# A change to a kernel

A Trainium2 kernel in raw Bass. Each change is traced through the code before it is run; then its result is given, and at the end why.

## The inputs

From the reference program:

~~~python
D_MODEL = 1024
BATCH = 1
SEQ = 512
DEPTH = 1
N_HEADS_A = 8
HEAD_DIM_A = 64
N_IDX_HEADS = 16
IDX_DIM = 64
TOPK_MAX = 256
N_HEADS_B = 8
QK_NOPE_DIM = 64
QK_ROPE_DIM = 32
V_DIM_B = 64
Q_LORA = 384
KV_LORA = 256
D_MIX = N_HEADS_A * HEAD_DIM_A + N_HEADS_B * V_DIM_B
D_FF = 2816
ROPE_THETA = 10000.0
EPS = 1e-6
Q_BLOCK = 128
PROJ_SIZES = (
    N_HEADS_A * HEAD_DIM_A,
    HEAD_DIM_A,
    HEAD_DIM_A,
    N_IDX_HEADS * IDX_DIM,
    IDX_DIM,
    N_IDX_HEADS,
    Q_LORA,
    KV_LORA,
    QK_ROPE_DIM,
)
D_PROJ = sum(PROJ_SIZES)
CTX_LEN = 256
GRID_W = 64
D_CONV = 1024
CONV_W = 3
N_Q_HEADS = 8
N_KV_HEADS = 2
HEAD_DIM = 128
GROUP = N_Q_HEADS // N_KV_HEADS
N_MOD = 9
Q_W = N_Q_HEADS * HEAD_DIM
KV_W = N_KV_HEADS * HEAD_DIM
PIECE_WIDTHS = (D_CONV, D_CONV, D_CONV, Q_W, KV_W, KV_W, 2 * D_MODEL)
D_IN = int(sum(PIECE_WIDTHS))
SPLITS = tuple(int(s) for s in np.cumsum(PIECE_WIDTHS)[:-1])
_drawn_inputs = setup_inputs
def setup_inputs(seed=0):
    out = dict(first_inputs(seed))
    for name, value in second_inputs(seed + 1).items():
        if name != "x":
            out[name + "_2"] = value
    return out
def setup_inputs(seed=0):
    import zlib
    import numpy as np
    out = dict(_drawn_inputs(seed))
    spreads = {}
    factors = {'g_q_lat': 5.279,
     'g_kv_lat': 3.717,
     'ctx_2': 8.0,
     'c_ctx_2': 3.475,
     'b_mod_2': 2.702,
     'norm1_g_2': 3.57,
     'norm3_g_2': 3.589,
     'q_norm_g_2': 8.0,
     'k_norm_g_2': 8.0}
    for name, (base, spread) in spreads.items():
        noise = np.random.default_rng([zlib.crc32(name.encode()), seed]).standard_normal(out[name].shape)
        drawn = base * np.exp(spread * noise) if base else spread * noise
        out[name] = __import__('jax').numpy.asarray(drawn.astype(out[name].dtype))
    for name, factor in factors.items():
        out[name] = (out[name] * factor).astype(out[name].dtype)
    return out
~~~

## The kernel

This version passes the check below. Parts that the changes do not touch are left out, as marked.

~~~python
import concourse.bass as bass
from concourse import mybir
from contextlib import ExitStack
P = 128
F32 = mybir.dt.float32
F32R = mybir.dt.float32r
ACT = mybir.ActivationFunctionType
ALU = mybir.AluOpType
AX = mybir.AxisListType
ds = bass.ds
T, TC, D, DFF = 512, 256, 1024, 2816
KD = D // P
# ... lines 13 to 18 left out
NT = T // P
HA, HB = 8, 8
HC, KVC, TK = 8, 2, T + TC
IDX_HEADS, TOPK = 16, 128
# ... lines 23 to 36 left out
        self.sem, self.n, self.turn = sem, 0, 0
# ... lines 38 to 43 left out
def build(nc, inp, out):
    ctx = ExitStack()
    with ctx:
        def sb(name, shape, dt=F32, st=ctx):
            return st.enter_context(nc.sbuf_tensor(name, shape, dt))
        def sem(name):
            return ctx.enter_context(nc.semaphore(name))
        X = sb("X", [P, KD, T])
        NH = sb("NH", [P, KD, T + TC], F32R)
        NL = sb("NL", [P, KD, T + TC], F32R)
# ... lines 54 to 56 left out
        ident, ones = sb("ident", [P, P]), sb("ones", [P, P])
        vecs = sb("vecs", [P, NVEC])
        eps, warm = sb("eps", [P, 1]), sb("warm", [P, 1])
        SA = sb("SA", [P, 2, T + TC])
        VA = sb("VA", [P, 2, T + TC])
        RB = sb("RB", [P, T])
        CV2 = sb("CV2", [P, KD, 2])
        MOD = sb("MOD", [P, NMOD * KD, 2])
# ... lines 65 to 70 stand in the diff
        CX = sb("CX", [P, KD, TC], F32, ff)
        MW = [sb(f"MW{s}", [P, KD, P], F32, ff) for s in range(2)]
        CXIN = sb("CXIN", [P, KD, TC], F32, ff)
        ff.close()
        ld = ExitStack()
        XIN = sb("XIN", [P, T // P, D], F32, ld)
# ... lines 77 to 81 left out
        VAP = sb("VAP", [P, NT, 2, P], F32, a1)
        BIAS = sb("BIAS", [P, NT - 1, T], F32, a1)
        CM = sb("CM", [P, T], F32, a1)
# ... lines 85 to 87 left out
        early = ExitStack()
# ... lines 89 to 92 left out
        WI = sb("WI", [P, NT, IDX_HEADS], F32, early)
# ... lines 94 to 105 left out
        MH, ML = sb("MH", [P, KD, T], F32R, mix), sb("ML", [P, KD, T], F32R, mix)
# ... lines 107 to 114 left out
        PS = ctx.enter_context(nc.psum_tensor("PS", [P, 8 * 512], F32))
        B = [PS[:, i * 512:(i + 1) * 512] for i in range(8)]
        G, U, CG, CU = (B[0], B[2]), (B[1], B[3]), (B[4], B[6]), (B[5], B[7])
        w_loaded = [sem(f"w_loaded{s}") for s in range(2)]
        w_hi, w_lo = sem("w_hi"), sem("w_lo")
        pe_done = sem("pe_done")
        psum_free = sem("psum_free")
        h_split = sem("h_split")
# ... lines 123 to 128 stand in the diff
        x_loaded = [sem(f"x_loaded{t}") for t in range(NT)]
        c_loaded, v_loaded = sem("c_loaded"), sem("v_loaded")
        tp_done, tp_out = sem("tp_done"), sem("tp_out")
        rope_y, rope_mm, rope_out = sem("rope_y"), sem("rope_mm"), sem("rope_out")
        lat_out = sem("lat_out")
        a_loaded = sem("a_loaded")
        ix_mm, ix_relu, ix_acc = sem("ix_mm"), sem("ix_relu"), sem("ix_acc")
        v_zero, v_mm, v_out = sem("v_zero"), sem("v_mm"), sem("v_out")
        pj_mm, pj_k, pj_y, pj_sw, pj_out = (sem(f"pj_{c}") for c in ("mm", "k", "y", "sw", "out"))
        at_s, at_m, at_e, at_r, at_t, at_c = (sem(f"at_{c}") for c in "smertc")
        at_v, at_h, at_o, at_d = sem("at_v"), sem("at_h"), sem("at_o"), sem("at_d")
        conv_s = sem("conv_s")
        y_split, y_part = sem("y_split"), sem("y_part")
# ... lines 142 to 159 left out
        def loaded(b0, u, i=0):
            return i * 32 + 16 * sum(dmas[(b0 + u) % 2:b0 + u + 1:2])
        ffn1 = plan_ffn()
        w_in_b = [plan(1, 4 if j == 4 else 1 if j == 9 else 2) for j in range(10)][0]
        v_b, pj_b = plan(1), plan(2, 3)
        wo_b = plan(KD // 2)
        ffn2 = plan_ffn()
        ffn3 = plan_ffn()
        conv_b, bg_b, gc_b, ga_b = plan(KD), plan(KD // 2), plan(KD), plan(KD // 2)
        q_b, k_b, v2_b = plan(HC // 2), plan(1), plan(1)
        ba_b, wo2_b = plan(KD // 2), plan(KD // 2)
        ffn4 = plan_ffn()
        NB = len(dmas)
        NF = DFF // P
        G0 = {"ffn1": 0, "ffn2": NF, "ffn3": 2 * NF, "conv": 3 * NF, "gc": 3 * NF + KD, "ffn4": 3 * NF + 2 * KD}
        H0 = {"ffn1": 0, "ffn2": NF, "ffn3": 2 * NF, "ffn4": 3 * NF}
        M0 = {"ffn1": 0, "wo": NF + 12, "ffn2": NF + 12 + KD // 2}
        assert M0["ffn2"] + NF + 12 == NMOD * KD
        WARM = 24
        NCTX = 5 * KD
        MACC = RB[:, :].rearrange("p (t v c) -> p t v c", t=2, v=2)
        def vectors(m0):
            return 2 if m0 < NCTX else 1
        def mod(i, k, v):
            return MOD[:, ds(k + i * KD, 1), v:v + 1].rearrange("p a b -> p (a b)")
# ... lines 185 to 192 stand in the diff
                with eng.Fori(0, (n - lead) // 2) as i:
                    for u in range(lead, lead + 2):
                        yield i * 2 + (b0 + u), i * 2 + u, (b0 + u) % 2, i * 32 + loaded(b0, u + 1)
        def after(b, n):
            return None if isinstance(b, int) and b + n < 1 else b + n
        def wait(eng, s, value):
            if value is not None:
                eng.wait_ge(s, value)
        norms = []
        class Norm:
            def __init__(self, src, n, tok, gain, dst=None, shift=None, ready=None, early=False):
                self.src, self.n, self.tok, self.gain, self.dst, self.shift = src, n, tok, gain, dst, shift
                self.ready = ready
                self.base, self.no = sum(m.n for m in norms), len(norms)
# ... lines 207 to 215 stand in the diff
            return X[:, k, :]
        def n_dst(k):
            return NH[:, k, 0:T], NL[:, k, 0:T]
        def items_of(n):
            found = []
            for half, t in enumerate(W_IN_TILES[2 * n:2 * n + 2]):
# ... lines 222 to 254 left out
        def p_slot2(u):
            return (VA, SA)[u % 4 // 2][:, u % 2, :]
        def stat(t, u):
            return t[:, u % 4:u % 4 + 1]
# ... lines 259 to 273 stand in the diff
        def ctx_in(t):
            return CXIN[:, t * 4:t * 4 + 4, :]
        def c_dst(k):
            return NH[:, k, T:T + TC], NL[:, k, T:T + TC]
        def modulated(which, src, tok, dst, ready, early=False):
            i, v = MODULATED[which][1] - 1, MODULATED[which][2]
            return Norm(src, KD, tok, lambda k: GS[:, which, k:k + 1], dst,
                        shift=lambda k: MOD[:, i * KD + k, v:v + 1], ready=ready, early=early)
        norm_c1 = modulated(1, c_src, TC, c_dst, lambda k: (ctx_out, 2 * TC // P))
# ... lines 283 to 289 stand in the diff
        HN += [(k_b, 1, j, TC, "k_norm", KT[:, j, 0:TC]) for j in range(KVC)]
        def hn_of(b):
            return [i for i, h in enumerate(HN) if h[0] == b]
# ... lines 293 to 299 left out
        def _(sp):
            sp.dma_start(ident[:, :], inp["ident"]).then_inc(c_loaded, 16)
# ... lines 302 to 316 left out
            def gate_up(b0, n, wg, cg, wu, cu, m0=None):
                for b, j, s, _ in stage(sp, b0, n):
                    wait(sp, w_lo, after(b, -1))
                    raw = RAW[s][:, :].rearrange("p (h k c) -> p h k c", h=2, k=KD)
                    sp.dma_start(raw[:, 0], weights(wg, 0, KD, j * P + cg, P)).then_inc(w_loaded[s], 16)
                    sp.dma_start(raw[:, 1], weights(wu, 0, KD, j * P + cu, P)).then_inc(w_loaded[s], 16)
                    mods(b0, j, s, m0)
            def pairs(b0, n, w, k0, kn, c0, straight=False, m0=None):
                for b, j, s, _ in stage(sp, b0, n, straight):
                    wait(sp, w_lo, after(b, -1))
                    raw = RAW[s][:, 0:kn * 2 * P].rearrange("p (k c) -> p k c", k=kn)
                    h = kn // 2
                    sp.dma_start(raw[:, 0:h], weights(w, k0, h, j * (2 * P) + c0, 2 * P)).then_inc(w_loaded[s], 16)
                    sp.dma_start(raw[:, h:kn], weights(w, k0 + h, kn - h, j * (2 * P) + c0, 2 * P))\
                        .then_inc(w_loaded[s], 16)
                    mods(b0, j, s, m0)
            def ffn(stages, wg, cg, wu, cu, wd, last=False, m0=None):
                k0 = 0
                for c, (kn, (bg, bd)) in enumerate(zip(CHUNKS, stages)):
                    gate_up(bg, kn, wg, cg + k0 * P, wu, cu + k0 * P, m0)
                    m1 = None if m0 is None else m0 + kn
                    pairs(bd, KD // 2, wd, k0, kn, 0, last and c == 2, m1)
                    m0 = None if m0 is None else m1 + KD // 2
                    k0 += kn
# ... lines 341 to 396 left out
            sp.wait_ge(out_s, 16 * NT)
        @block.tensor
        def _(pe):
            def transposes(src_of, no, first_waits):
                for t in range(32):
                    if first_waits and t % KD == 0:
                        pe.wait_ge(first_waits[t // KD], 16)
                    if t >= 4:
                        pe.wait_ge(tp_out, no * 32 + t - 3)
                    pe.transpose(B[t % 4][:, 0:P], src_of(t), ident[:, :]).then_inc(tp_done, 1)
# ... lines 407 to 422 stand in the diff
            def begin(b):
                pe.wait_ge(w_lo, b + 1)
                wait(pe, psum_free, after(b, -1))
            def tile(outs, wt, xs, kn, ready=None):
                for k in range(kn):
                    if ready is not None:
                        pe.wait_ge(ready[0], ready[1] + k + 1)
                    wh, wl = wt(k)
                    for o, (xh, xl) in zip(outs, xs):
                        pe.matmul(o, wh, xh(k), start=k == 0, stop=False)
                        pe.matmul(o, wh, xl(k), start=False, stop=False)
                    for o, (xh, xl) in zip(outs, xs):
                        last = pe.matmul(o, wl, xh(k), start=False, stop=k == kn - 1)
                return last
            def tiles(outs, wt, xs, kn, ready=None):
                for k in range(kn):
                    if ready is not None:
                        pe.wait_ge(ready[0], ready[1] + k + 1)
                    for half in range(2):
                        wh, wl = wt(half, k)
                        for o, (xh, xl) in zip(outs[half], xs):
                            pe.matmul(o, wh, xh(k), start=k == 0, stop=False)
                            pe.matmul(o, wh, xl(k), start=False, stop=False)
                        for o, (xh, xl) in zip(outs[half], xs):
                            last = pe.matmul(o, wl, xh(k), start=False, stop=k == kn - 1)
                return last
            def part(h, l, a, b):
                return (lambda k: h[:, k, a:b]), (lambda k: l[:, k, a:b])
# ... lines 451 to 459 left out
            def gate_up(b0, n, xs, banks, ready, m0=None, xu=None, ready_u=None):
                for b, j, s, _ in stage(pe, b0, n):
                    begin(b)
                    def wt(half, k):
                        c = (half * KD + k) * P
                        return WH[s][:, c:c + P], WL[s][:, c:c + P]
                    if xu:
                        tile(banks[0][s], lambda k: wt(0, k), xs, KD, ready)
                        last = tile(banks[1][s], lambda k: wt(1, k), xu, KD, ready_u)
                    else:
                        last = tiles((banks[0][s], banks[1][s]), wt, xs, KD, ready)
                    last.then_inc(pe_done, 1)
                    mods(b0, j, s, m0)
            def pairs(b0, n, xs, banks, kn, ready=None, straight=False, m0=None):
                for b, j, s, _ in stage(pe, b0, n, straight):
                    begin(b)
# ... lines 476 to 482 stand in the diff
            xcb = [[[G[s][:, :], CG[s][:, 0:TC]] for s in range(2)], [[U[s][:, :], CU[s][:, 0:TC]] for s in range(2)]]
            XS = [part(NH, NL, 0, T)]
            XCS = XS + [part(NH, NL, T, T + TC)]
            HS = [part(HH, HL, 0, T)]
            HCS = HS + [part(HH, HL, T, T + TC)]
            def ffn(stages, m, h0, xs, hs, banks, last=False, m0=None):
# ... lines 489 to 495 stand in the diff
            pe.wait_ge(c2_s, 2)
            transposes(lambda t: XIN[:, t // KD, (t % KD) * P:(t % KD + 1) * P], 0, x_loaded)
            norm(norm1, None)
            ffn(ffn1, norm1, H0["ffn1"], XS, HS, xb, m0=M0["ffn1"])
            norm(norm_mix, w_in_b)
            def items(n):
                for i, (kind, half, _) in enumerate(ITEMS[n], ITEM0[n]):
                    y = COPY0[n] + COPIED[n].index(half)
                    src = SA[:, y % 2, 0:T]
# ... lines 505 to 517 left out
            for n in range(10):
# ... lines 519 to 521 left out
                def wt(half, k):
                    c = (half * KD + k) * P
                    return WH[s][:, c:c + P], WL[s][:, c:c + P]
# ... lines 525 to 631 left out
            for u in range(-AHEAD, len(UNITS)):
# ... lines 633 to 636 left out
                if u >= 0:
                    turn(u)
# ... lines 639 to 645 stand in the diff
            pe.wait_ge(ctx_loaded, 16 * (TC // P))
            for n in range(2 * TC // P):
                for f in range(4):
                    o = (n % 2) * 4 + f
                    last = pe.transpose(B[n][:, f * P:(f + 1) * P], ctx_in(n // 2)[:, o // 2, (o % 2) * P:(o % 2 + 1) * P],
                                        ident[:, :])
                last.then_inc(ctx_tp, 1)
            pe.wait_ge(norm_rms, norm_final.no + 1)
            norm(norm_c1, None)
            pe.wait_ge(norm_rms, norm_c1.no + 1)
            norm(norm_x1, None)
            ffn(ffn3, norm_x1, H0["ffn3"], XCS, HCS, xcb)
            norm(norm_x2, conv_b)
            pe.wait_ge(norm_rms, norm_x2.no + 1)
            norm(norm_c2, None)
            gate_up(conv_b, KD, XS, xb, (norm_lo, norm_x2.low))
            pairs(bg_b, KD // 2, XS, xb, KD)
            gate_up(gc_b, KD, XS, xb, None, xu=[part(YH, YL, 0, T)], ready_u=(y_split, 0))
            pairs(ga_b, KD // 2, XS, xb, KD)
            def head_sums(b):
                for i in hn_of(b):
                    tok = HN[i][3]
# ... lines 668 to 681 left out
            for n in range(HC // 2 + 1):
# ... lines 683 to 691 left out
                for half in range(2):
                    def wt(k):
                        c = (k * 2 + half) * P
                        return WH[s][:, c:c + P], WL[s][:, c:c + P]
# ... lines 696 to 751 left out
            for u in range(-AHEAD, len(UNITS2)):
                if u + AHEAD < len(UNITS2):
                    scores2(u + AHEAD)
                if u >= 0:
                    turn2(u)
                    if u % 4 == 3:
# ... lines 758 to 764 stand in the diff
            pe.wait_ge(norm_x, norm_out.base + KD)
            transposes(lambda t: X[:, t % KD, (t // KD) * P:(t // KD + 1) * P], 1, None)
        @block.scalar
        def _(act):
            def split(s, at, b):
                act.wait_ge(w_loaded[1 - s], at)
                wait(act, pe_done, after(b, 0))
                act.activation(WH[1 - s][:, :], RAW[1 - s][:, :], ACT.Copy).then_inc(w_hi, 1)
            def norm_roots(m):
                act.activation(warm[:, :], eps[:, :], ACT.Sqrt)
                for k in range(m.n):
                    act.wait_ge(*m.ready(k))
                    if m.early and k >= 3:
                        act.wait_ge(norm_acc, m.acc + k - 2)
                    if not m.early and k >= 2:
# ... lines 780 to 786 stand in the diff
                    for k in range(m.n):
                        act.wait_ge(norm_x, m.base + k + 1)
                        if m.shift:
                            ins = act.activation(m.dst(k)[0], VA[:, k % 2, 0:m.tok], ACT.Identity, bias=m.shift(k))
# ... lines 791 to 802 stand in the diff
                        act.activation(SA[:, s, T:tok], CG[s][:, 0:tok - T], func)
                    act.activation(SA[:, s, 0:T], G[s][:, :], func).then_inc(gate_done, 1)
            def only_split(b0, n, straight=False):
# ... lines 806 to 814 stand in the diff
            act.wait_ge(c2_s, 2)
            act.wait_ge(v_loaded, 16)
            for v, name in enumerate(("c", "c_ctx")):
# ... lines 818 to 828 stand in the diff
                    if i >= 2:
                        done = [ITEM0[m] + len([x for x in ITEMS[m] if x[1] <= h]) for m in range(10) for h in COPIED[m]]
                        act.wait_ge(rope_mm, done[i - 2])
                    act.activation(SA[:, i % 2, 0:T], (G, U)[half][b % 2][:, :], ACT.Copy).then_inc(rope_y, 1)
# ... lines 833 to 835 left out
            for q in range(1, NT):
                for h in range(IDX_HEADS):
# ... lines 838 to 840 left out
                    act.activation(SA[:, n % 2, 0:(q + 1) * P], B[n % 2][:, 0:(q + 1) * P], ACT.Relu).then_inc(ix_relu, 1)
# ... lines 842 to 870 left out
            def heads(g):
# ... lines 872 to 874 left out
                act.activation(o, i, ACT.Copy).then_inc(at_h, 1)
            for u in range(-AHEAD, len(UNITS)):
# ... lines 877 to 882 left out
                if u >= 0:
                    if u % PER_GROUP == 0 and u:
                        heads(u // PER_GROUP - 1)
# ... lines 886 to 892 stand in the diff
                act.wait_ge(ctx_tp, n + 1)
                act.activation(CX[:, (n % 2) * 4:(n % 2) * 4 + 4, (n // 2) * P:(n // 2 + 1) * P],
# ... lines 895 to 907 stand in the diff
                    norm_high(norm_c2)
            gate_up(gc_b, KD, T, func=ACT.Sigmoid)
            for b, j, s, at in stage(act, ga_b, KD // 2):
                split(s, at, b)
                act.wait_ge(pe_done, b + 1)
# ... lines 913 to 916 left out
            for b in range(q_b, k_b + 1):
                split(b % 2, loaded(b, 1), b)
                act.wait_ge(pe_done, b + 1)
# ... lines 920 to 931 left out
            def exp2(u):
# ... lines 933 to 935 left out
                act.activation(p_slot2(u), PS[:, (u % 2) * 1024:(u % 2) * 1024 + TK], ACT.Exp,
                               bias=stat(NM, u), scale=float(P) ** -0.5, accum_out=stat(DEN, u)).then_inc(at2_e, 1)
            def turned2(u):
                n = u // 4
                for x in range(2):
# ... lines 941 to 943 left out
                    act.activation(PT2[:, 3 * x:3 * x + 3, u % 4, :],
                                   B[4 + (2 * u + x) % 3][:, 0:3 * P].rearrange("p (t q) -> p t q", q=P),
                                   ACT.Copy).then_inc(at2_c, 1)
            def heads2(n):
                act.wait_ge(at2_v, n + 1)
                g, q = n // NT, n % NT
                act.activation(NH[:, g * 4:g * 4 + 4, q * P:(q + 1) * P],
                               B[7][:, :].rearrange("p (h q) -> p h q", h=4), ACT.Copy).then_inc(at2_h, 1)
# ... lines 952 to 956 left out
                        heads2(u // 4 - 1)
                    turned2(u)
# ... lines 959 to 965 stand in the diff
        def _(dve):
            own = Count(dve_s)
            def split(s, b):
                dve.wait_ge(w_hi, b + 2)
                dve.tensor_tensor(WL[1 - s][:, :], RAW[1 - s][:, :], WH[1 - s][:, :].bitcast(F32),
                                  ALU.subtract).then_inc(w_lo, 1)
# ... lines 972 to 977 stand in the diff
                    if m.shift:
                        ins = dve.scalar_tensor_tensor(out=l, in0=VA[:, k % 2, 0:m.tok], scalar=m.shift(k),
                                                       in1=h.bitcast(F32), op0=ALU.add, op1=ALU.subtract)
                    else:
                        ins = dve.tensor_tensor(l, VA[:, k % 2, 0:m.tok], h.bitcast(F32), ALU.subtract)
                    ins.then_inc(norm_lo, 1)
                for k in range(m.n):
# ... lines 985 to 991 stand in the diff
                if m.dst:
                    low(m.n - 1)
            def mods(b0, j, s, m0):
                if m0 is None:
# ... lines 996 to 998 left out
                for k in range(KD):
                    if k:
                        dve.wait_ge(mod_s, j * KD + (KD * m0 + k))
                    for v in range(vectors(m0)):
                        o = MACC[:, t, v, :]
                        if k:
                            last = dve.scalar_tensor_tensor(out=o, in0=MW[t][:, k, :], scalar=CV2[:, k, v:v + 1],
# ... lines 1006 to 1016 left out
            def gate_up(b0, n, tok, g0, h0, m0=None):
                for b, j, s, at in stage(dve, b0, n):
                    mods(b0, j, s, m0)
                    split(s, b)
                    dve.wait_ge(gate_done, j + (g0 + 1))
                    wait(dve, h_split, after(j + h0, -1))
                    if tok > T:
                        dve.tensor_tensor(VA[:, s, T:tok], SA[:, s, T:tok], CU[s][:, 0:tok - T], ALU.mult)
                    dve.tensor_tensor(VA[:, s, 0:T], SA[:, s, 0:T], U[s][:, :], ALU.mult).then_inc(psum_free, 1)
                    mods_out(b0, j, s, m0)
            def down(b0, tok, by, by_ctx, straight=False, m0=None):
                for b, j, s, at in stage(dve, b0, KD // 2, straight):
# ... lines 1029 to 1037 stand in the diff
                                                     scalar=by_ctx(j * 2 + half), in1=o, op0=ALU.mult, op1=ALU.add)
# ... lines 1039 to 1044 stand in the diff
                g0, h0, m0 = G0[name], H0[name], M0.get(name)
# ... lines 1046 to 1052 stand in the diff
                for t in range(32):
                    dve.wait_ge(tp_done, no * 32 + t + 1)
                    dve.tensor_copy(dst_of(t), B[t % 4][:, 0:P]).then_inc(tp_out, 1)
            dve.memset(ones[:, :], 1.0).then_inc(c2_s, 1)
            dve.wait_ge(c2_s, 1)
            dve.memset(eps[:, :], EPS).then_inc(c2_s, 1)
# ... lines 1059 to 1061 left out
            dve.tensor_tensor(WL[0][:, :], RAW[0][:, :], WH[0][:, :].bitcast(F32), ALU.subtract).then_inc(w_lo, 1)
# ... lines 1063 to 1068 left out
            for n in range(10):
# ... lines 1070 to 1086 left out
                for i, (kind, half, dst) in enumerate(ITEMS[n], ITEM0[n]):
# ... lines 1088 to 1091 left out
                    if kind == "wi":
                        ins = dve.tensor_scalar(WI[:, :, :], turned[:, :, 96:96 + IDX_HEADS],
                                                float(IDX_HEADS * 64) ** -0.5, None, ALU.mult)
                    elif kind == "va":
                        dve.tensor_copy(VAP[:, :, 0, 0:64], turned[:, :, 64:128])
                        ins = dve.tensor_copy(VAP[:, :, 1, 64:128], turned[:, :, 64:128])
                    else:
# ... lines 1099 to 1103 left out
                        ins = dve.tensor_tensor(d, a, RB[r, :], ALU.add)
# ... lines 1105 to 1159 left out
            def masked(u):
# ... lines 1161 to 1165 left out
                bias = CM[:, (NT - 1 - q) * P:T] if kind == "b" or q == 0 else BIAS[:, q - 1, 0:keys]
# ... lines 1167 to 1184 left out
            for u in range(-AHEAD, len(UNITS)):
# ... lines 1186 to 1197 left out
                if n is not None:
                    negated(u + AHEAD, n)
                if u >= 0:
# ... lines 1201 to 1207 stand in the diff
            c = VEC["b_mod"][0]
            for v, n in enumerate((NMOD * KD, NCTX)):
                own.settle(dve, dve.tensor_tensor(MOD[:, 0:n, v], MOD[:, 0:n, v], vecs[:, c:c + n], ALU.add))
            for n, (name, i, v) in enumerate(MODULATED):
# ... lines 1212 to 1224 left out
            for b, j, s, at in stage(dve, conv_b, KD):
# ... lines 1226 to 1228 left out
                dve.tensor_tensor(VA[:, s, 1:T + 1], SA[:, s, 0:T], U[s][:, :], ALU.mult).then_inc(psum_free, 1)
                dve.wait_ge(psum_free, b + 1)
                o = M[:, ds(j, 1), :].rearrange("p a t -> p (a t)")
                for tap in range(3):
                    w = vecs[:, ds(j + (VEC["conv"][0] + tap * KD), 1)]
                    src = VA[:, s, tap:tap + T]
                    if tap == 0:
                        dve.tensor_scalar(o, src, w, None, ALU.mult).then_inc(conv_s, 1)
                    else:
                        dve.wait_ge(conv_s, j * 3 + (tap + 1))
                        dve.scalar_tensor_tensor(out=o, in0=src, scalar=w, in1=o, op0=ALU.mult, op1=ALU.add)\
                            .then_inc(conv_s, 1)
            dve.wait_ge(conv_s, 3 * KD + 1)
            for b, j, s, at in stage(dve, bg_b, KD // 2, True):
                split(s, b)
                if j == 0:
                    norm(norm_c2)
                    dve.wait_ge(norm_lo, norm_c2.low + KD)
                dve.wait_ge(pe_done, b + 1)
                if j:
                    dve.wait_ge(y_split, 2 * j)
                for half in range(2):
                    last = dve.tensor_tensor(VA[:, half, 0:T], (G, U)[half][s][:, :], M[:, 2 * j + half, :], ALU.mult)
                last.then_inc(psum_free, 1)
            dve.wait_ge(psum_free, gc_b)
            for b, j, s, at in stage(dve, gc_b, KD):
                split(s, b)
                dve.wait_ge(gate_done, j + (G0["gc"] + 1))
                dve.wait_ge(pe_done, b + 1)
                dve.tensor_tensor(M[:, ds(j, 1), :].rearrange("p a t -> p (a t)"), SA[:, s, 0:T], U[s][:, :],
                                  ALU.mult).then_inc(psum_free, 1)
# ... lines 1260 to 1320 left out
            for b, j, s, at in stage(dve, ba_b, KD // 2, True):
                split(s, b)
                dve.wait_ge(pe_done, b + 1)
                if j:
                    dve.wait_ge(y_split, KD + 2 * j)
                for half in range(2):
                    own.inc(dve.tensor_tensor(VA[:, half, 0:T], (G, U)[half][s][:, :], GA[:, 2 * j + half, :], ALU.mult))
                for half in range(2):
# ... lines 1329 to 1335 stand in the diff
            transposed(1, lambda t: XIN[:, t // KD, (t % KD) * P:(t % KD + 1) * P])
        @block.gpsimd
        def _(pool):
            def hidden(b0, n, tok, g0):
                for b, j, s, _ in stage(pool, b0, n):
                    pool.wait_ge(psum_free, b + 1)
                    h = HH[:, ds(j, 1), 0:tok].rearrange("p a t -> p (a t)")
                    l = HL[:, ds(j, 1), 0:tok].rearrange("p a t -> p (a t)")
                    pool.tensor_copy(h, VA[:, s, 0:tok]).then_inc(pool_s, 1)
                    pool.wait_ge(pool_s, j + (g0 + 1))
                    pool.tensor_tensor(l, VA[:, s, 0:tok], h.bitcast(F32), ALU.subtract).then_inc(h_split, 1)
            def ffn(stages, tok, g0):
                for kn, (bg, bd) in zip(CHUNKS, stages):
                    hidden(bg, kn, tok, g0)
                    g0 += kn
# ... lines 1351 to 1359 left out
            def norm(m):
                for k in range(1, m.n - 2):
                    pool.wait_ge(norm_sq, m.base + k + 1)
                    if k > 1:
                        pool.wait_ge(norm_acc, m.acc + k - 1)
                    pool.tensor_tensor(squares(m, 0), squares(m, 0), squares(m, k), ALU.add).then_inc(norm_acc, 1)
# ... lines 1366 to 1438 left out
~~~

## The check

Each version is built for the chip and then run in the instruction-level simulator with its race detector on. The run must end, and the outputs must be finite and agree with the reference within bounds. A version can fail by a data race, a semaphore race, a deadlock, NaN or inf, wrong values, a read of memory that it has not written, or a refusal by the build. The simulator fills memory that was never written with NaN and refuses most reads of bytes that still belong to an earlier tile.

## Change 1, to the kernel above

~~~diff
--- before.py
+++ after.py
@@ -65,6 +65,7 @@
         NM, DEN = sb("NM", [P, 4]), sb("DEN", [P, 4])
         GS = sb("GS", [P, 5, KD])
         HG = sb("HG", [P, 3, KD])
+        RT = sb("RT", [P, 2 * NT])
         ff = ExitStack()
         HH = sb("HH", [P, HMAX, T + TC], F32R, ff)
         HL = sb("HL", [P, HMAX, T + TC], F32R, ff)
@@ -123,6 +124,8 @@
         gate_done = sem("gate_done")
         norm_sq, norm_mm, norm_rms = sem("norm_sq"), sem("norm_mm"), sem("norm_rms")
         norm_x, norm_hi, norm_lo, norm_acc = sem("norm_x"), sem("norm_hi"), sem("norm_lo"), sem("norm_acc")
+        norm_dg, norm_bc = sem("norm_dg"), sem("norm_bc")
+        half_mm, half_x = sem("half_mm"), sem("half_x")
         mod_loaded = [sem(f"mod_loaded{s}") for s in range(2)]
         mod_s = sem("mod_s")
         mod_done, mod_out = sem("mod_done"), sem("mod_out")
@@ -185,8 +188,8 @@
         MODULATED = (("norm1", 1, 0), ("norm1", 1, 1), ("norm2", 4, 0), ("norm2", 4, 1), ("norm3", 7, 0))
         HALVED = ((2, 0), (2, 1), (8, 0))
         block = ctx.enter_context(nc.Block())
-        def stage(eng, b0, n, straight=False):
-            lead = n if straight else 2 if b0 == 0 else 0
+        def stage(eng, b0, n, straight=False, lead=0):
+            lead = n if straight else 2 if b0 == 0 else lead
             for j in range(lead):
                 yield b0 + j, j, (b0 + j) % 2, (loaded(b0, j + 1) if b0 + j + 1 < len(dmas) else None)
             if lead < n:
@@ -207,9 +210,16 @@
                 self.early, self.sums = early, 3 if early else n
                 self.mm, self.acc = sum(m.sums for m in norms), sum(m.n - 3 for m in norms if m.early)
                 self.low = sum(m.n for m in norms if m.dst)
+                self.cols = tok // P
+                self.dg = sum(m.cols for m in norms)
                 norms.append(self)
         def roots(m):
-            return RB[:, 0:T] if m.tok == T else SA[:, 0, T:T + TC]
+            return RT[:, 0:NT] if m.tok == T else RT[:, NT:NT + TC // P]
+        def diagonal(m, t):
+            d = RB[:, 0:T] if m.tok == T else SA[:, 0, T:T + TC]
+            return d[:, t * P:(t + 1) * P]
+        def norm_bank(m):
+            return B[5] if m.tok < T or m is norm_kv else B[7]
         def squares(m, k):
             return VA[:, 0, 0:m.tok] if m.early and k == 0 else SA[:, k % 2, 0:m.tok]
         def x_src(k):
@@ -259,15 +269,20 @@
         norm1 = Norm(x_src, KD, T, lambda k: vec("g_ffn1", k), n_dst, ready=lambda k: (tp_out, 25 + k))
         def pj_bank(i):
             return B[(6, 5)[i % 2]][0:96, :]
+        TAILS = [ffn1[-1][1] + KD // 2 - 1, wo_b + KD // 2 - 1, ffn2[-1][1] + KD // 2 - 1, ffn3[-1][1] + KD // 2 - 1,
+                 wo2_b + KD // 2 - 1, ffn4[-1][1] + KD // 2 - 1]
+        def pairs_ready(b0):
+            return lambda k: ((half_x, TAILS.index(b0 + KD // 2 - 1) + 1) if k == KD - 2
+                              else (psum_free, b0 + k // 2 + 1))
         def stream_ready(stages):
-            return lambda k: (psum_free, stages[-1][1] + k // 2 + 1)
+            return pairs_ready(stages[-1][1])
         norm_mix = Norm(x_src, KD, T, lambda k: vec("g_mix", k), n_dst, ready=stream_ready(ffn1), early=True)
         norm_q = Norm(lambda k: CQ[:, k, :], 3, T, lambda k: vec("g_q_lat", k), n_dst,
                       ready=lambda k: (lat_out, k + 1))
         norm_kv = Norm(lambda k: CQ[:, 3 + k, :], 2, T, lambda k: vec("g_kv_lat", k), lambda k: n_dst((3, 7)[k]),
                        ready=lambda k: (lat_out, k + 4))
         norm2 = Norm(x_src, KD, T, lambda k: vec("g_ffn2", k), n_dst,
-                     ready=lambda k: (psum_free, wo_b + k // 2 + 1), early=True)
+                     ready=pairs_ready(wo_b), early=True)
         norm_final = Norm(x_src, KD, T, lambda k: vec("g_final", k), None, ready=stream_ready(ffn2), early=True)
         def c_src(k):
             return CX[:, k, :]
@@ -283,7 +298,7 @@
         norm_x1 = modulated(0, x_src, T, n_dst, lambda k: (norm_x, norm_final.base + k + 1))
         norm_x2 = modulated(2, x_src, T, n_dst, stream_ready(ffn3), True)
         norm_c2 = modulated(3, c_src, TC, c_dst, stream_ready(ffn3))
-        norm_x3 = modulated(4, x_src, T, n_dst, lambda k: (psum_free, wo2_b + k // 2 + 1), True)
+        norm_x3 = modulated(4, x_src, T, n_dst, pairs_ready(wo2_b), True)
         norm_out = Norm(x_src, KD, T, lambda k: vec("final", k), None, ready=stream_ready(ffn4), early=True)
         HN = [(q_b + j // 2, 0, j % 2, T, "q_norm", QT[:, j, :]) for j in range(HC)]
         HN += [(k_b, 0, j, T, "k_norm", KT[:, j, TC:TK]) for j in range(KVC)]
@@ -407,16 +422,26 @@
             def norm(m, banks_free):
                 if m is norm_x2:
                     pe.wait_ge(psum_free, banks_free)
-                for k in ((0, m.n - 2, m.n - 1) if m.early else range(m.n)):
+                sums = (0, m.n - 2, m.n - 1) if m.early else range(m.n)
+                for i, k in enumerate(sums):
                     if m.early and k == 0:
                         pe.wait_ge(norm_acc, m.acc + m.n - 3)
                     else:
                         pe.wait_ge(norm_sq, m.base + k + 1)
-                    pe.matmul(B[7][:, 0:m.tok], ones[:, :], squares(m, k),
-                              start=k == 0, stop=k == m.n - 1).then_inc(norm_mm, 1)
+                    for t in range(m.cols):
+                        last = pe.matmul(norm_bank(m)[:, t:t + 1], squares(m, k)[:, t * P:(t + 1) * P], ones[:, 0:1],
+                                         start=i == 0 and t == 0, stop=k == m.n - 1, skip_group_check=True)
+                    last.then_inc(norm_mm, 1)
                 wait(pe, psum_free, banks_free)
-                if m.dst and m.tok == T and m.n == KD:
-                    busy(WARM)
+                warm_up = m.dst and m.tok == T and m.n == KD
+                if warm_up:
+                    busy(WARM // 3)
+                for t in range(m.cols):
+                    pe.wait_ge(norm_dg, m.dg + t + 1)
+                    pe.matmul(norm_bank(m)[:, t * P:(t + 1) * P], ones[:, :], diagonal(m, t), start=True, stop=True)\
+                        .then_inc(norm_bc, 1)
+                if warm_up:
+                    busy(WARM // 2)
             def busy(n):
                 for _ in range(n):
                     pe.matmul(B[6][:, 0:P], ident[:, :], ones[:, :], start=True, stop=True)
@@ -476,7 +501,11 @@
                     def wt(half, k):
                         c = (k * 2 + half) * P
                         return WH[s][:, c:c + P], WL[s][:, c:c + P]
-                    last = tiles((banks[0][s], banks[1][s]), wt, xs, kn, ready)
+                    if isinstance(b, int) and b in TAILS:
+                        tile(banks[0][s], lambda k: wt(0, k), xs, kn, ready).then_inc(half_mm, 1)
+                        last = tile(banks[1][s], lambda k: wt(1, k), xs, kn)
+                    else:
+                        last = tiles((banks[0][s], banks[1][s]), wt, xs, kn, ready)
                     last.then_inc(pe_done, 1)
                     mods(b0, j, s, m0)
             xb = [[[G[s][:, :]] for s in range(2)], [[U[s][:, :]] for s in range(2)]]
@@ -489,7 +518,7 @@
                 for c, (kn, (bg, bd)) in enumerate(zip(CHUNKS, stages)):
                     gate_up(bg, kn, xs, banks, (norm_lo, m.low) if c == 0 else None, m0)
                     m1 = None if m0 is None else m0 + kn
-                    pairs(bd, KD // 2, hs, banks, kn, (h_split, h0), last and c == 2, m1)
+                    pairs(bd, KD // 2, hs, banks, kn, (h_split, h0), c == 2, m1)
                     m0 = None if m0 is None else m1 + KD // 2
                     h0 += kn
             pe.wait_ge(c_loaded, 16)
@@ -639,7 +668,7 @@
                     if u % PER_GROUP == PER_GROUP - 1:
                         heads(u // PER_GROUP)
             pe.wait_ge(at_o, NG)
-            pairs(wo_b, KD // 2, XS, xb, KD, m0=M0["wo"])
+            pairs(wo_b, KD // 2, XS, xb, KD, straight=True, m0=M0["wo"])
             norm(norm2, ffn2[0][0])
             ffn(ffn2, norm2, H0["ffn2"], XS, HS, xb, m0=M0["ffn2"])
             norm(norm_final, ffn3[0][0])
@@ -758,7 +787,7 @@
                         heads2(u // 4)
             pe.wait_ge(at2_o, KVC * NT)
             pairs(ba_b, KD // 2, XS, xb, KD)
-            pairs(wo2_b, KD // 2, [part(MH, ML, 0, T)], xb, KD, (y_split, KD))
+            pairs(wo2_b, KD // 2, [part(MH, ML, 0, T)], xb, KD, (y_split, KD), straight=True)
             norm(norm_x3, ffn4[0][0])
             ffn(ffn4, norm_x3, H0["ffn4"], XS, HS, xb, True)
             norm(norm_out, NB)
@@ -780,7 +809,7 @@
                         act.wait_ge(norm_mm, m.mm + k - 1)
                     act.activation(squares(m, k), m.src(k), ACT.Square).then_inc(norm_sq, 1)
                 act.wait_ge(norm_mm, m.mm + m.sums)
-                act.activation(roots(m), B[7][:, 0:m.tok], ACT.Sqrt, bias=eps[:, :],
+                act.activation(roots(m), norm_bank(m)[:, 0:m.cols], ACT.Sqrt, bias=eps[:, :],
                                scale=1.0 / (m.n * P)).then_inc(norm_rms, 1)
             def norm_high(m):
                 if m.dst:
@@ -791,12 +820,15 @@
                         else:
                             ins = act.activation(m.dst(k)[0], VA[:, k % 2, 0:m.tok], ACT.Copy)
                         ins.then_inc(norm_hi, 1)
-            def norm(m):
+            def norm(m, ahead=None):
                 norm_roots(m)
+                if ahead is not None:
+                    split(ahead % 2, loaded(ahead, 1), ahead)
                 norm_high(m)
-            def gate_up(b0, n, tok, func=ACT.Silu):
-                for b, j, s, at in stage(act, b0, n):
-                    split(s, at, b)
+            def gate_up(b0, n, tok, func=ACT.Silu, ahead=False):
+                for b, j, s, at in stage(act, b0, n, lead=2 if ahead else 0):
+                    if not (ahead and isinstance(j, int) and j == 0):
+                        split(s, at, b)
                     act.wait_ge(pe_done, b + 1)
                     wait(act, psum_free, after(b, -1))
                     if tok > T:
@@ -806,9 +838,9 @@
                 for b, j, s, at in stage(act, b0, n, straight):
                     if at is not None:
                         split(s, at, b)
-            def ffn(stages, tok, last=False):
+            def ffn(stages, tok, last=False, ahead=True):
                 for c, (kn, (bg, bd)) in enumerate(zip(CHUNKS, stages)):
-                    gate_up(bg, kn, tok)
+                    gate_up(bg, kn, tok, ahead=ahead and c == 0)
                     only_split(bd, KD // 2, last and c == 2)
             act.wait_ge(w_loaded[0], loaded(0, 0))
             act.activation(WH[0][:, :], RAW[0][:, :], ACT.Copy).then_inc(w_hi, 1)
@@ -818,11 +850,12 @@
                 last = act.activation(CV2[:, :, v], vecs[:, VEC[name][0]:VEC[name][0] + KD], ACT.Silu)
             last.then_inc(act_s, 1)
             norm(norm1)
-            ffn(ffn1, T)
-            norm(norm_mix)
+            ffn(ffn1, T, ahead=False)
+            norm(norm_mix, w_in_b)
             for n in range(10):
                 b = w_in_b + n
-                split(b % 2, loaded(b, 1), b)
+                if n:
+                    split(b % 2, loaded(b, 1), b)
                 for i, half in enumerate(COPIED[n], COPY0[n]):
                     if i == COPY0[n]:
                         act.wait_ge(pe_done, b + 1)
@@ -886,7 +919,7 @@
                     turned(u)
             heads(NG - 1)
             only_split(wo_b, KD // 2)
-            norm(norm2)
+            norm(norm2, ffn2[0][0])
             ffn(ffn2, T)
             norm(norm_final)
             for n in range(2 * TC // P):
@@ -895,13 +928,16 @@
                                B[n][:, :].rearrange("p (f c) -> p f c", f=4), ACT.Copy).then_inc(ctx_out, 1)
             norm_roots(norm_c1)
             norm_roots(norm_x1)
+            b = ffn3[0][0]
+            split(b % 2, loaded(b, 1), b)
             norm_high(norm_c1)
             norm_high(norm_x1)
             ffn(ffn3, T + TC)
             norm_roots(norm_x2)
+            split(conv_b % 2, loaded(conv_b, 1), conv_b)
             norm_roots(norm_c2)
             norm_high(norm_x2)
-            gate_up(conv_b, KD, T, func=ACT.Copy)
+            gate_up(conv_b, KD, T, func=ACT.Copy, ahead=True)
             for b, j, s, at in stage(act, bg_b, KD // 2, True):
                 split(s, at, b)
                 if j == 0:
@@ -959,7 +995,7 @@
             heads2(len(UNITS2) // 4 - 1)
             only_split(ba_b, KD // 2)
             only_split(wo2_b, KD // 2)
-            norm(norm_x3)
+            norm(norm_x3, ffn4[0][0])
             ffn(ffn4, T, True)
             norm(norm_out)
         @block.vector
@@ -972,6 +1008,10 @@
             def norm(m):
                 dve.wait_ge(norm_rms, m.no + 1)
                 own.settle(dve, dve.reciprocal(roots(m), roots(m)))
+                for t in range(m.cols):
+                    dve.tensor_scalar(diagonal(m, t), ident[:, :], roots(m)[:, t:t + 1], None, ALU.mult)\
+                        .then_inc(norm_dg, 1)
+                dve.wait_ge(norm_bc, m.dg + m.cols)
                 def low(k):
                     dve.wait_ge(norm_hi, m.low + k + 1)
                     h, l = m.dst(k)
@@ -985,7 +1025,7 @@
                     if m.dst and k >= 2:
                         dve.wait_ge(norm_lo, m.low + k - 1)
                     o = VA[:, k % 2, 0:m.tok] if m.dst else m.src(k)
-                    dve.scalar_tensor_tensor(out=o, in0=m.src(k), scalar=m.gain(k), in1=roots(m),
+                    dve.scalar_tensor_tensor(out=o, in0=m.src(k), scalar=m.gain(k), in1=norm_bank(m)[:, 0:m.tok],
                                              op0=ALU.mult, op1=ALU.mult).then_inc(norm_x, 1)
                     if m.dst and k:
                         low(k - 1)
@@ -1029,9 +1069,15 @@
                     mods(b0, j, s, m0)
                     if at is not None:
                         split(s, b)
-                    dve.wait_ge(pe_done, b + 1)
+                    tail = isinstance(b, int) and b in TAILS
+                    if tail:
+                        dve.wait_ge(half_mm, TAILS.index(b) + 1)
+                    else:
+                        dve.wait_ge(pe_done, b + 1)
                     dve.wait_ge(psum_free, b)
                     for half, bank in enumerate((G, U)):
+                        if tail and half:
+                            dve.wait_ge(pe_done, b + 1)
                         if tok > T:
                             o = CX[:, ds(j * 2 + half, 1), :].rearrange("p a t -> p (a t)")
                             dve.scalar_tensor_tensor(out=o, in0=(CG, CU)[half][s][:, 0:tok - T],
@@ -1039,6 +1085,8 @@
                         o = X[:, ds(j * 2 + half, 1), :].rearrange("p a t -> p (a t)")
                         last = dve.scalar_tensor_tensor(out=o, in0=bank[s][:, :], scalar=by(j * 2 + half), in1=o,
                                                         op0=ALU.mult, op1=ALU.add)
+                        if tail and half == 0:
+                            last.then_inc(half_x, 1)
                     last.then_inc(psum_free, 1)
                     mods_out(b0, j, s, m0)
             def ffn(stages, tok, name, by, by_ctx=None, last=False):
@@ -1046,7 +1094,7 @@
                 for c, (kn, (bg, bd)) in enumerate(zip(CHUNKS, stages)):
                     gate_up(bg, kn, tok, g0, h0, m0)
                     m1 = None if m0 is None else m0 + kn
-                    down(bd, tok, by, by_ctx, last and c == 2, m1)
+                    down(bd, tok, by, by_ctx, c == 2, m1)
                     m0 = None if m0 is None else m1 + KD // 2
                     g0, h0 = g0 + kn, h0 + kn
             def transposed(no, dst_of):
@@ -1201,7 +1249,7 @@
                     if u % PER_GROUP == 1 and u > 1:
                         heads(u // PER_GROUP - 1)
             heads(NG - 1)
-            down(wo_b, T, lambda t: 1.0, None, m0=M0["wo"])
+            down(wo_b, T, lambda t: 1.0, None, straight=True, m0=M0["wo"])
             norm(norm2)
             ffn(ffn2, T, "ffn2", lambda t: 0.5)
             dve.wait_ge(mod_out, NMOD * KD)
@@ -1329,7 +1377,7 @@
                     dve.wait_ge(dve_s, own.n)
                     last = dve.tensor_tensor(VA[:, half, 0:T], VA[:, half, 0:T], M[:, 2 * j + half, :], ALU.add)
                 last.then_inc(psum_free, 1)
-            down(wo2_b, T, lambda t: mod(5, t, 0), None)
+            down(wo2_b, T, lambda t: mod(5, t, 0), None, straight=True)
             norm(norm_x3)
             ffn(ffn4, T, "ffn4", lambda t: HG[:, 2, ds(t, 1)], None, True)
             norm(norm_out)
~~~

### Trace

1. The diff, hunk by hunk.
- New SBUF `RT` [P, 8]; new semaphores `norm_dg`, `norm_bc`, `half_mm`, `half_x`.
- `stage` takes `lead`. `Norm` gains `cols` and `dg`.
- `roots` moves to `RT`. `diagonal` lies in `RB` or `SA[:, 0, T:]`. `norm_bank` is B[5] or B[7].
- `TAILS` and `pairs_ready`: chunk 6 waits on `half_x`, the others on `psum_free`.
- PE `norm`: column sums, then diagonal broadcasts into the norm bank.
- PE `pairs`: on tail stages half 0 finishes first; some calls become straight.
- ACT: `norm_roots` reads `cols` columns; `split` of the next stage moves ahead into norms.
- DVE: `norm` makes diagonals and then reads the bank; `down` handles tails.

2. Arithmetic of the sums. `squares(m, k)[:, t*P:(t+1)*P]` is stationary and `ones[:, 0:1]` moving, so the output is [128, 1] at column t. `start=i == 0 and t == 0` clears the bank's bits once. By the Trainium skill's PSUM page, a later matmul without the flag overwrites where the bit is clear and adds where it is set. Columns 1 to 3 overwrite on the first k and add afterwards, which is correct.

3. Broadcast. `ones.T @ diag(r)` puts r[token] on every partition. The t = 1 matmul has start=True and clears bits, not data, so column block 0 survives. ACT's read of the sums precedes this write through `norm_rms`, then DVE, then `norm_dg`. DVE reads the bank after `norm_bc`. The operands are fp32, and each `scalar_tensor_tensor` has only one tensor input in PSUM. This is legal.

4. RB against `MACC`. The mods' PE reads of RB are issued before the norm's sums on the in-order PE. DVE writes the diagonal after `norm_rms`, which follows `norm_mm`. That closes it.

5. Tail stages. For `wo_b`, PE does half 0, then `half_mm`; DVE waits `half_mm` and increments `half_x` on X chunk 6. Half 1 waits `pe_done`, then increments `psum_free`. ACT's k = 6 waits `half_x`, k = 7 waits `psum_free` at tail + 1. With straight stages b is an int on both PE and DVE, so both take the tail path. In ffn3, CX chunk 6 is written before the X chunk 6 operation that carries the increment. These counts agree.

6. Ahead splits. `split(ahead % 2, loaded(ahead, 1), ahead)` needs `pe_done` >= ahead, which holds after the previous stage. SP's load of ahead + 1 waits `w_lo` >= ahead, already reached. `gate_up` then skips only j = 0, and its lead of 2 makes j an int there. `w_hi` is still incremented once per stage.

7. Does the longer life of the norm bank meet a later PE write? The products of the first trip on `xb` use B[0] to B[3] only. ffn3 uses `xcb`, with `CG, CU = (B[4], B[6]), (B[5], B[7])`, so the parity of its first stage matters.
Stages are planned in order. ffn1 is 22 + 12 = 34, and the assert on `M0` confirms 22 and 12, since 34 + 4 + 34 = 72. Then w_in is 10 (34 to 43), v_b 1 (44), pj_b 2 (45, 46), wo_b 4 (47 to 50), ffn2 34 (51 to 84). ffn3 starts at 85, so s = 1. This takes `plan(n, ...)` as n stages; its body is left out, but each use of the results agrees.

8. Stage 85 by hand. PE `gate_up` has `ready = (norm_lo, norm_x1.low)`. `begin(85)` needs `w_lo` >= 86 and `psum_free` >= 84, both reached once ffn2 ends. At k = 0 PE waits `norm_lo` >= low + 1, then half 0 writes B[2] and B[6], half 1 writes B[3] and `CU[1][:, 0:TC]`, which is B[7][:, 0:256], with start=True.
DVE in `norm(norm_x1)` has `in1=norm_bank(m)[:, 0:m.tok]`, B[7][:, 0:512], for every k. `low(0)` runs in iteration k = 1 and posts that first `norm_lo`. Iterations k = 2 to 7 still read B[7].

9. Does any wait order these? `busy(WARM // 2)` is PE work, only a delay. `norm_bc` orders the broadcast before the reads, not the reads before stage 85. `psum_free` does not count norm reads. The k = 0 write and the reads of k = 2 to 7 are unordered on one bank and the same bytes. Previously DVE read `RB`, so B[7] was free once ACT had taken the roots. This is a race; the reads may also see gate products instead of 1/rms.

10. norm_c1 uses B[5]. PE's ffn3 waits `norm_lo` of norm_x1, posted after norm_c1 in `norm_hi`/`norm_lo` order, so B[5] is closed. For norm_x1's own sums in B[7] after norm_final's reads: PE first passes norm_c1's `norm_dg`, which DVE posts after norm_final's reads. Closed.

11. norm_c2. PE runs `norm(norm_c2, None)` before `gate_up(conv_b, ...)`, and now waits there for `norm_dg` at c2.dg + 1. DVE calls `norm(norm_c2)` only in the `bg_b` loop at j = 0, after `dve.wait_ge(conv_s, 3 * KD + 1)`. The conv loop needs conv_b's products from PE; ACT's gate_done there waits `pe_done` at conv_b + 1. PE waits for DVE, and DVE waits for PE. The cycle is certain if the run gets that far. Before the change PE's norm_c2 needed only ACT's squares, so the late DVE call was harmless.

12. Ranking. Both faults hold on every schedule: nothing orders step 8, and nothing breaks step 11. Stage 85 runs a whole ffn3 (34 stages) before conv_b at 119. A detector that reports at the access meets the race on B[7] first; if races were reported only after a finished run, the hang would appear instead. The forecast is a data race between PE's stage 85 write and DVE's norm_x1 reads, with the norm_c2 deadlock behind it.

Verdict before the run: it fails with a data race (chance of passing: 3 in 100).

### Result

The version failed with a data race.

~~~text
PsumBankConflict: PSUM bank conflict (core 0): PE WRITE(PS) and the earlier DVE READ(PS) both use PSUM bank 7, partitions 0-31, and nothing orders them: the earlier instruction is DVE instruction #1879 and engine PE is only synchronized with DVE instructions through #1878.
Prior Instruction I-15348 : DVE TensorScalarPtr wait:S[norm_lo]>=38 out=[dt.float32@VA_set:[[1536, 128], [1, 512]]] in=[dt.float32@X_set+1024:[[4096, 128], [1, 512]], dt.float32@GS_set+2:[[40, 128], [1, 1]], dt.float32@PS_set+3584:[[4096, 128], [1, 512]]] op0=AluOpType.mult reverse0=False op1=AluOpType.mult reverse1=False apply_transpose=False is_tensor_scalar_addr=False is_scalar_tensor_tensor=True is_tensor_tensor_scan=False negate_second_output=False  update:S[norm_x]++1
Current Instruction I-5509 :  PE Matmult out=[dt.float32@PS_set+3584:[[4096, 128], [1, 256]]] in=[dt.float32r@NH_set+512:[[6144, 128], [1, 256]], dt.float32r@WH1_set+1024:[[2048, 128], [1, 128]]] start_tensor_calc=True stop_tensor_calc=False tile_size=(128, 128) tile_position=(0, 0) 
~~~

## Trying a fix

Step 9 found this. DVE #1879 is `norm_x1` at k = 2 (`GS_set+2`, `norm_lo` >= 38), reading `PS_set+3584`, bank 7; PE's `Matmult` from `WH1_set+1024` is stage 85, half 1, k = 0. The patch also mends step 11's cycle.

~~~diff
--- before.py
+++ after.py
@@ -420,5 +420,10 @@
                         pe.wait_ge(tp_out, no * 32 + t - 3)
                     pe.transpose(B[t % 4][:, 0:P], src_of(t), ident[:, :]).then_inc(tp_done, 1)
-            def norm(m, banks_free):
+            def spread(m):
+                for t in range(m.cols):
+                    pe.wait_ge(norm_dg, m.dg + t + 1)
+                    pe.matmul(norm_bank(m)[:, t * P:(t + 1) * P], ones[:, :], diagonal(m, t), start=True, stop=True)\
+                        .then_inc(norm_bc, 1)
+            def norm(m, banks_free, later=False):
                 if m is norm_x2:
                     pe.wait_ge(psum_free, banks_free)
@@ -437,8 +442,6 @@
                 if warm_up:
                     busy(WARM // 3)
-                for t in range(m.cols):
-                    pe.wait_ge(norm_dg, m.dg + t + 1)
-                    pe.matmul(norm_bank(m)[:, t * P:(t + 1) * P], ones[:, :], diagonal(m, t), start=True, stop=True)\
-                        .then_inc(norm_bc, 1)
+                if not later:
+                    spread(m)
                 if warm_up:
                     busy(WARM // 2)
@@ -684,9 +687,11 @@
             pe.wait_ge(norm_rms, norm_c1.no + 1)
             norm(norm_x1, None)
+            pe.wait_ge(norm_x, norm_x1.base + KD)
             ffn(ffn3, norm_x1, H0["ffn3"], XCS, HCS, xcb)
             norm(norm_x2, conv_b)
             pe.wait_ge(norm_rms, norm_x2.no + 1)
-            norm(norm_c2, None)
+            norm(norm_c2, None, later=True)
             gate_up(conv_b, KD, XS, xb, (norm_lo, norm_x2.low))
+            spread(norm_c2)
             pairs(bg_b, KD // 2, XS, xb, KD)
             gate_up(gc_b, KD, XS, xb, None, xu=[part(YH, YL, 0, T)], ready_u=(y_split, 0))
~~~

`norm_x` at `norm_x1.base + KD` counts all eight reads of B[7] before stage 85. The `norm_c2` sums stay early for ACT, while `spread` follows `conv_b`, where DVE can reach its diagonals without a PE stage of `bg_b`. The conv and `bg_b` stages write only B[0] to B[3], so B[5] keeps its contents. The residual risk is a left-out use of B[5] or SA, or another fault in the half of the run not yet reached. Chance of passing: 77 in 100.

The patched version passed the check.

The pass confirms both mends together, on the simulator and not on a chip. The `norm_x` wait cures the race. It also holds half 0's first products, which write no norm bank, and gives up stage 85's overlap with the later scalings. `spread` after `conv_b` makes PE wait for DVE's conv taps before `bg_b`. No run showed the cycle of step 11 or tested either hunk alone. Likely another bank for `norm_x1`, such as B[4], would also do.

## Why change 1 failed

The deciding rule, in the message and the Trainium skill's PSUM page, is that two engines on one bank and quadrant need an order. In the kernel before the change `roots` was in `RB`, so B[7] was free after `norm_rms`. A chip would be harmed (not run): the page gives an error status and wrong reads, and here the bytes are overwritten too.

The trace in hindsight. Steps 7 to 9 decided it: parity from stage 85, `CU[1]` on B[7], and a first wait met by `low(0)`. The message also bears out norm_x1.low = 37 (8 + 8 + 3 + 2 + 8 + 8).

Step 9 is false in "may also see gate products": half 1 loads `wu`, so B[7] takes up products.

Step 7 rested on the unseen body of `plan`; the result settles the parity, not each stage number.

Step 11's cycle on `norm_dg` follows from the printed order of PE and DVE, but the failing run stopped before it. The patched version does not have it.

To carry over. When an operand that another engine still reads stays in PSUM instead of SBUF, find the next write to its bank and quadrant, with the parity of the stage that makes it, and check that some wait before that write covers the last read, not just the first chunk's result.
